# A change to a kernel

A Trainium2 kernel in Tile. Each change is traced through the code before it is run; then its result is given, and at the end why.

## The inputs

From the reference program:

~~~python
D_MODEL = 1024
BATCH = 1
SEQ = 256
DEPTH = 1
CHUNK = 64
Q_BLOCK = 128
RMS_EPS = 1e-6
ROPE_THETA = 10000.0
MAX_STREAM_OFFSET_CHUNKS = 512
DA_HEADS = 8
DA_HEAD_DIM = 64
DA_QK_WIDTH = DA_HEADS * 2 * DA_HEAD_DIM
DA_V_DIM = 2 * DA_HEAD_DIM
DA_V_WIDTH = DA_HEADS * DA_V_DIM
MLA_HEADS = 8
MLA_Q_RANK = 384
MLA_KV_RANK = 256
MLA_NOPE_DIM = 128
MLA_ROPE_DIM = 64
MLA_V_DIM = 128
MLA_QK_DIM = MLA_NOPE_DIM + MLA_ROPE_DIM
MLA_V_WIDTH = MLA_HEADS * MLA_V_DIM
IN_SPLITS = (DA_QK_WIDTH, DA_QK_WIDTH, DA_V_WIDTH, MLA_Q_RANK, MLA_KV_RANK, MLA_ROPE_DIM,
             D_MODEL, D_MODEL)
IN_COLS = sum(IN_SPLITS)
D_FF = ((8 * D_MODEL // 3 + 255) // 256) * 256
DEPTH_2 = 2
N_MIXERS = 2
N_RET_LAYERS = (DEPTH_2 + N_MIXERS - 1) // N_MIXERS
N_SB_LAYERS = DEPTH_2 // N_MIXERS
PLE_DIM = 256
D_FF_2 = 2816
FFN_RES_WEIGHT = 0.5
RET_HEADS = 4
RET_DK = D_MODEL // RET_HEADS
RET_QK = RET_HEADS * RET_DK
RET_DV = 2 * RET_DK
RET_V = RET_HEADS * RET_DV
RET_CHUNK = 128
def setup_inputs(seed=0):
    out = dict(first_inputs(seed))
    for name, value in second_inputs(seed + 1).items():
        if name != "x":
            out[name + "_2"] = value
    return out
def setup_inputs(seed=0):
    import zlib
    import numpy as np
    out = dict(_drawn_inputs(seed))
    spreads = {}
    factors = {'q_a_norm': 5.659,
     'kv_a_norm': 3.984,
     'lambda_q1': 2.746,
     'lambda_k1': 7.796,
     'lambda_q2': 8.0,
     'lambda_k2': 3.137,
     'da_subln': 4.724}
    for name, (base, spread) in spreads.items():
        noise = np.random.default_rng([zlib.crc32(name.encode()), seed]).standard_normal(out[name].shape)
        drawn = base * np.exp(spread * noise) if base else spread * noise
        out[name] = __import__('jax').numpy.asarray(drawn.astype(out[name].dtype))
    for name, factor in factors.items():
        out[name] = (out[name] * factor).astype(out[name].dtype)
    return out
~~~

## The kernel

This version passes the check below. Parts that the changes do not touch are left out, as marked.

~~~python
import math
from contextlib import ExitStack
import numpy as np
import concourse.bass as bass
import concourse.tile as tile
from concourse import mybir
from concourse._compat import with_exitstack
F32 = mybir.dt.float32
F32R = mybir.dt.float32r
I32 = mybir.dt.int32
AF = mybir.ActivationFunctionType
ALU = mybir.AluOpType
AX = mybir.AxisListType
PSUM = bass.MemoryType.PSUM
P = 128
T = 256
D = 1024
KT = D // P
FF = 2816 // P
EPS = 1e-6
GN_EPS = 1e-5
NEG = -1e30
LAMBDA_INIT = 0.8 - 0.6 * math.exp(-0.3 * 0)
DA_SCALE = 64.0**-0.5
MLA_SCALE = 192.0**-0.5
SB_SCALE = 128.0**-0.5
MAGIC = 12582912.0
C1 = 6.28125
C2 = float(np.float32(math.floor((2 * math.pi - C1) * 2**20) / 2**20))
C3 = float(np.float32(2 * math.pi - C1 - C2))
PI_IN = 3.1415925
CHUNK = 2048
SUB = 512
WB = 12
REST_AT = 7
WARM = 8
NORM_AT = {1: (2, 4), 4: (7,)}
FILL_LATENTS = (24, 28)
FILL_DA, FILL_MLA = (30, 48, 26), (8, 10, 10)
FILL_RET = (30, 40)
FILL_STICK = (10, 10, 24)
TURN_AT = 3
WCOLS = 4204 * P
HIDDEN = ((0, 4), (4, 8), (8, 12), (12, 16), (16, 20), (20, 22))
R_MIX, R_FFN, R_G2 = 0, 1, 2
V_MIX_PRE, V_MIX_POST, V_FFN_PRE, V_FFN_POST = 0, 8, 16, 24
V_QA, V_KVA, V_SUBLN, V_GN, V_G2 = 32, 35, 37, 38, 54
NV = 54 + 2 * 8 * 8
# ... lines 49 to 56 left out
    for at in (192, 448):
# ... lines 58 to 72 left out
        at = 256 * h
# ... lines 74 to 76 left out
class Weights:
    def __init__(self):
        self.parts = []
    def __call__(self, at, n=P):
        for c0, c1, hi, lo in self.parts:
            if c0 <= at and at + n <= c1:
                return hi[:, at - c0 : at - c0 + n], lo[:, at - c0 : at - c0 + n]
        raise ValueError((at, n))
class Filler:
    def __init__(self):
        self.tasks, self.done = [], set()
    def add(self, key, task, when=lambda: True):
        self.tasks.append([key, task, when, False])
    def step(self):
        for t in self.tasks:
            if t[3] or t[2]():
                t[3] = True
                try:
                    n = next(t[1])
                except StopIteration:
                    self.tasks.remove(t)
# ... lines 98 to 102 left out
    def fill(self, n):
        while n > 0:
            got = self.step()
            if not got:
                return
            n -= got
    def until(self, key):
        while key not in self.done:
            assert self.step(), (key, [t[0] for t in self.tasks])
class Build:
    def __init__(self, ctx, tc, aps):
        self.ctx, self.tc, self.nc = ctx, tc, tc.nc
        self.aps = aps
        self.plan = []
        self.at = 0
        pool = lambda name, bufs, **k: ctx.enter_context(tc.tile_pool(name=name, bufs=bufs, **k))
# ... lines 119 to 125 left out
        self.psm = pool("psm", 4, space=PSUM)
        self.psa = pool("psa", 4, space=PSUM)
        self.filler, self.behind, self.late = Filler(), None, []
        self.later = None
    def chunk(self, blocks, each=None):
# ... lines 131 to 134 left out
        r = self.raw.tile([P, CHUNK], F32, name="w_raw", tag="r")
        w = self.aps["w"][self.at : self.at + P * n].rearrange("(p n) -> p n", p=P)
        self.at += P * n
        if each is None:
            nc.sync.dma_start(r[:, :n], w)
        ends = np.cumsum([len(cols) for *_, cols in blocks]).tolist()
        pieces = -(-n // SUB)
        W, c0 = Weights(), 0
        for i in range(pieces):
            c1 = min(e for e in ends if e * pieces >= n * (i + 1))
            hi = self.hip.tile([P, SUB], F32R, name="w_hi", tag="a")
            lo = self.lop.tile([P, SUB], F32R, name="w_lo", tag="b")
            m = c1 - c0
            if each is not None:
                each(i)
                nc.sync.dma_start(r[:, c0:c1], w[:, c0:c1])
            nc.scalar.copy(hi[:, :m], r[:, c0:c1])
            nc.vector.tensor_sub(lo[:, :m], r[:, c0:c1], hi[:, :m].bitcast(F32))
            W.parts.append((c0, c1, hi, lo))
            c0 = c1
        return W
    def mm3(self, ps, w, x, start, stop):
        nc = self.nc
        mm = lambda a, b, **k: nc.tensor.matmul(ps, a, b, skip_group_check=True, **k)
        mm(w[0], x[0], start=start, stop=False)
        mm(w[0], x[1], start=False, stop=False)
        self.behind = mm(w[1], x[0], start=False, stop=stop).ins
    def mat(self, *a, **k):
        steps = self.mat_steps(*a, **k)
        while True:
            try:
                next(steps)
            except StopIteration as e:
                return e.value
    def mat_steps(self, specs, X, nk, each=None, then=None, avail=None):
        n = len(specs)
        mm = lambda *a, **k: self.nc.tensor.matmul(*a, skip_group_check=True, **k)
        ps = [self.main_ps() for _ in range(0, n, 2)]
        outs = [ps[i // 2][:, i % 2, :] for i in range(n)]
        steps = -(-nk * n * P // CHUNK)
        per = -(-nk // steps)
        for k0 in range(0, nk, per):
            ks = range(k0, min(nk, k0 + per))
            W = self.chunk([(name, lead, k, cols) for k in ks for name, lead, cols in specs], each)
            for k in ks:
                while avail is not None and avail() <= k:
                    yield 0
                hi, lo = X[0][:, k, :], X[1][:, k, :]
                w = [W(((k - k0) * n + i) * P) for i in range(n)]
                for i in range(n):
                    mm(outs[i], w[i][0], hi, start=k == 0 and i % 2 == 0, stop=False)
                    mm(outs[i], w[i][1], hi, start=False, stop=False)
                for i in range(n):
                    self.behind = mm(outs[i], w[i][0], lo, start=False, stop=k == nk - 1).ins
                if then is not None and k in NORM_AT[n]:
                    next(then, None)
                yield 3 * n
        return ps
    def columns(self, name, X, nk, first):
        spec = lambda m: (name, (0,), range(m * P, (m + 1) * P))
        for m in range(4):
            yield m, first[m // 2][:, m % 2, :]
        per = max(1, CHUNK // (nk * P))
        for m in range(4, KT):
            i = (m - 4) % per
            if i == 0:
                W = self.chunk([(*spec(x)[:2], k, spec(x)[2]) for x in range(m, m + per) for k in range(nk)])
            ps = self.main_ps()[:, 0, :]
            for k in range(nk):
                x = (X[0][:, k, :], X[1][:, k, :])
                self.mm3(ps, W((i * nk + k) * P), x, k == 0, k == nk - 1)
            yield m, ps
    def tokens(self, parts, X, nk, banks, groups, before=(None, None)):
        width = sum(len(cols) for *_, cols in parts)
        starts = np.cumsum([0] + [len(cols) for *_, cols in parts]).tolist()
        per = CHUNK // width
        for g in groups:
            at = {}
            for i in range(0, len(g), per):
                W = self.chunk([(name, lead, k, cols) for k in g[i : i + per] for name, lead, cols in parts])
                at.update({k: (W, x * width) for x, k in enumerate(g[i : i + per])})
            for b in range(2):
                if g is groups[0] and before[b] is not None:
                    before[b]()
                left = len(parts) * len(g)
                for j, (*_, cols) in enumerate(parts):
                    for k in g:
# ... lines 222 to 225 left out
                        if left == TURN_AT:
                            self.turn_at = self.behind
                yield b, g is groups[-1]
    def banks(self, pool, tag, n=512):
        return [[pool.tile([P, 512], F32, name="ps", tag=tag)[:, :n] for _ in range(2)] for _ in range(2)]
    def split(self, src, hi, lo, scale=None):
        nc = self.nc
        if scale is None:
            nc.scalar.copy(hi, src)
            nc.vector.tensor_sub(lo, src, hi.bitcast(F32))
        else:
            nc.scalar.activation(hi, src, AF.Copy, scale=scale)
            nc.vector.scalar_tensor_tensor(lo, src, scale, hi.bitcast(F32), op0=ALU.mult, op1=ALU.subtract)
    def sumsq(self, n, tile):
        nc = self.nc
        ss = self.psa.tile([P, 2], F32, name="ss", tag="a")
        acc = self.tmp.tile([P, T], F32, name="acc", tag="acc", bufs=1)
        for i in range(n):
            src = tile(i)
            sq = acc if i == 0 else self.tmp.tile([P, T], F32, name="sq", tag="sq")
            nc.scalar.activation(sq, src, AF.Square)
            if i:
                nc.gpsimd.tensor_add(acc, acc, sq)
            yield i, src
        for b in range(2):
            nc.tensor.matmul(
                ss[:, b : b + 1], acc[:, b * P : (b + 1) * P], self.ones[:, 0:1],
                start=b == 0, stop=b == 1, skip_group_check=True,
            )
        self.ss = ss
    def power(self, v, n):
        r = self.sm.tile([P, n], F32, name="r", tag=f"r{n}", bufs=4)
        self.nc.gpsimd.tensor_tensor(r, v, self.mhalf[:, :n], op=ALU.pow)
        return r
    def rstd(self, n, scale=1.0):
        v = self.sm.tile([P, 2], F32, name="v", tag="v")
        self.nc.vector.tensor_scalar(v, self.ss, scale / n, EPS, op0=ALU.mult, op1=ALU.add)
        return self.power(v, 2)
    def bcast(self, r):
        nc = self.nc
        rb = self.psa.tile([P, T], F32, name="rb", tag="a")
        for b in range(2):
            nc.tensor.matmul(
                rb[:, b * P : (b + 1) * P], r[:, b : b + 1].to_broadcast([P, P]), self.ident, start=True, stop=True
            )
        return rb
    def bcast_sb(self, r, tag, out=None):
        rb = self.bcast(r)
        if out is None:
            out = self.sm.tile([P, T], F32, name="rbs", tag=tag, bufs=1)
        self.nc.scalar.copy(out, rb)
        return out
    def halves(self):
        return [self.act.tile([P, KT, T], F32R, name=f"x_{x}", tag=f"x{x}") for x in ("hi", "lo")]
    def prenorm(self, g):
        nc = self.nc
        hi, lo = self.halves()
        pieces = iter(range(KT))
        def each(_):
            i = next(pieces)
            if i == REST_AT:
                self.loads()
            if i >= KT // 2:
                return
            k = 2 * i
            at = slice(k * P, (k + 2) * P)
            nc.sync.dma_start(self.h[:, :, at], self.aps["x"].rearrange("p (b d) -> p b d", b=2)[:, :, at])
            pt = self.psa.tile([P, 2, T], F32, name="xt", tag="a")
            for i in range(2):
                for b in range(2):
                    src = self.h[:, b, (k + i) * P : (k + i + 1) * P]
                    nc.tensor.transpose(pt[:, i, b * P : (b + 1) * P], src, self.ident)
            for i in range(2):
                gk = g[:, k + i : k + i + 1]
                if k + i == 0:
                    nc.vector.tensor_scalar_mul(hi[:, k, :], pt[:, i, :], gk)
                else:
                    nc.scalar.activation(hi[:, k + i, :], pt[:, i, :], AF.Copy, scale=gk)
            for i in range(2):
                self.last = nc.vector.scalar_tensor_tensor(
                    lo[:, k + i, :], pt[:, i, :], g[:, k + i : k + i + 1], hi[:, k + i, :].bitcast(F32),
                    op0=ALU.mult, op1=ALU.subtract,
                ).ins
        def rest():
            self.r = self.sm.tile([P, 2], F32, name="R", tag="R")
            for b in range(2):
                self.norm(b, self.r, 1.0)
            yield
            with self.at_pe():
                rb = self.bcast(self.r)
            self.rbs = self.sm.tile([P, T], F32, name="rbs", tag="rbs", bufs=1)
            nc.scalar.copy(self.rbs, rb)
        return (hi, lo), rest(), each
    def rms(self, sums, c):
        v = self.sm.tile([P, 1], F32, name="v1", tag="v1")
        self.nc.vector.tensor_scalar(v, sums[:, 0:1], sums[:, 1:2], c * EPS, op0=ALU.add, op1=ALU.add)
        return self.power(v, 1)
    def end_tile(self, name, n):
        pool, tag = self.ends[name] if isinstance(self.ends, dict) else (self.ends, name)
        return pool.tile([P, n], F32, name=name, tag=tag)
    def square(self, src, out, scale):
        sq = self.tmp.tile([P, 512], F32, name="sq", tag="sq")
        self.nc.scalar.activation(sq, src, AF.Square, scale=scale, accum_out=out)
    def residual(self, b, srcs, gains, c, scale):
        nc = self.nc
        with self.urgent():
            s = self.sm.tile([P, 2], F32, name="s2", tag="s2")
            og = self.end_tile("og", D).rearrange("p (j n) -> p j n", j=2)
            for j, src in enumerate(srcs):
                self.square(src, s[:, j : j + 1], math.sqrt(c / D) / scale)
                if j:
                    r = self.rms(s, c)
                nc.vector.tensor_mul(og[:, j, :], src, gains[:, j * 512 : (j + 1) * 512])
            if scale != 1.0:
                r1, r = r, self.sm.tile([P, 1], F32, name="r1", tag="r1s")
# ... lines 341 to 344 left out
    def features(self, b, X, g, R, c):
        nc = self.nc
        with self.urgent():
            tiles = []
            for j in range(2):
                pt = self.psa.tile([P, 4, P], F32, name="xt", tag="a")
                with self.tc.issue_after(self.turn_at):
                    for i in range(4):
                        k = 4 * j + i
                        nc.tensor.transpose(pt[:, i, :], self.h[:, b, k * P : (k + 1) * P], self.ident)
                tiles += [(4 * j + i, pt[:, i, :]) for i in range(4)]
            half = lambda x, k: X[x][:, k, b * P : (b + 1) * P]
            for k, t in tiles:
                a = nc.scalar.activation(half(0, k), t, AF.Copy, scale=g[:, k : k + 1])
            for k, t in tiles:
                v = nc.vector.scalar_tensor_tensor(
                    half(1, k), t, g[:, k : k + 1], half(0, k).bitcast(F32), op0=ALU.mult, op1=ALU.subtract
                )
        self.late.append(lambda: self.behind_tiles(a.ins, v.ins, lambda: self.norm(b, R, c)))
        if b and self.later is not None:
            self.late.append(lambda f=self.later: self.behind_tiles(a.ins, v.ins, f))
            self.later = None
    def behind_tiles(self, a, v, f):
        with self.tc.issue_after(a), self.tc.issue_after(v):
            f()
    def norm(self, b, R, c):
        s = self.sm.tile([P, 2], F32, name="s2", tag="s2")
        for j in range(2):
            self.square(self.h[:, b, j * 512 : (j + 1) * 512], s[:, j : j + 1], math.sqrt(c / D))
        self.nc.gpsimd.tensor_copy(R[:, b : b + 1], self.rms(s, c))
    def settle(self):
        while self.late:
            self.late.pop(0)()
    def next_stage(self, g, c=1.0):
        X = self.halves()
        R = self.sm.tile([P, 2], F32, name="R", tag="R")
        return X, R, [lambda b=b: self.features(b, X, g, R, c) for b in range(2)]
    def gain_row(self, i):
        t = self.end_tile("gr", D)
        self.nc.gpsimd.dma_start(t, self.aps["rows"][i : i + 1, :].to_broadcast([P, D]))
        return t
    def end_stage(self, name, lead, Y, nk, row, c=1.0, first=None, pend=()):
        gains = self.gain_row(row)
        half = lambda j: (name, lead, range(j * 512, (j + 1) * 512))
        if first is None:
            parts, tail = [half(0), half(1)], 4
            banks = self.banks(self.psm, "m")
        else:
            parts, tail = [half(1)], 8
            new = [self.main_ps() for _ in range(2)]
            banks = [[t.rearrange("p a t -> p (a t)")] for t in new]
        per = CHUNK // (512 * len(parts))
        ks = list(range(nk))
        groups = [ks[i : min(i + per, nk - tail)] for i in range(0, nk - tail, per)] + [ks[nk - tail :]]
        pend = list(pend)
        for b, done in self.tokens(parts, Y, nk, banks, groups):
            while pend:
                pend.pop(0)()
            if done:
                self.residual(b, [first[b], banks[b][0]] if first else banks[b], gains, c, 1.0)
    def vec(self, at, n):
        return self.vecs[:, at : at + n]
    def scaled(self, at, n, c):
        t = self.const.tile([P, n], F32, name=f"g{at}", tag=f"g{at}")
        self.nc.vector.tensor_scalar_mul(t, self.vec(at, n), c)
        return t
    def setup(self):
        nc, const, aps = self.nc, self.const, self.aps
        self.h = self.act.tile([P, 2, D], F32, name="h", tag="h")
        self.h0 = self.h.rearrange("p b d -> p (b d)").rearrange("p (k t) -> p k t", k=KT)
        self.vecs = const.tile([P, NV], F32, name="vecs")
        self.kc = const.tile([P, NK], F32, name="kc")
        nc.scalar.dma_start(self.kc[:, :P], aps["kc"][:, :P])
        nc.scalar.dma_start(self.vecs[:, :KT], aps["vecs"][:, :KT])
        self.pos = self.tmp.tile([P, T], I32, name="pos", tag="s")
        self.lam = self.tmp.tile([P, 4 * 64], F32, name="lam", tag="s")
        self.ident = self.kc[:, K_ID : K_ID + P]
        self.ones = const.tile([P, P], F32, name="ones")
        nc.vector.memset(self.ones, 1.0)
        dummy = self.psa.tile([P, P], F32, name="dummy", tag="a")
        for _ in range(WARM):
            nc.tensor.matmul(dummy, self.ones, self.ones, start=True, stop=True)
        self.mhalf = const.tile([P, 2], F32, name="mhalf")
        nc.vector.memset(self.mhalf, -0.5)
    def loads(self):
        nc, aps = self.nc, self.aps
        nc.sync.dma_start(self.kc[:, P:], aps["kc"][:, P:])
        nc.sync.dma_start(self.pos, aps["pos1"].to_broadcast([P, T]))
        nc.sync.dma_start(self.vecs[:, KT:], aps["vecs"][:, KT:])
        nc.sync.dma_start(self.lam, aps["lam"].to_broadcast([P, 4 * 64]))
    def setup_more(self):
        nc, const, aps = self.nc, self.const, self.aps
        mk = self.tmp.tile([1, 4 * P], F32, name="mk", tag="sq")
        nc.gpsimd.dma_start(mk, aps["mk"])
        masks = self.rounded(const, "masks", mk)
        self.q0, self.k1 = masks[:, 0:P], masks[:, P:]
        self.cos1, self.sin1 = self.rope_table("1", self.pos, self.kc[:, K_F1 : K_F1 + 1], const)
        lt = self.lam
        pr = self.tmp.tile([P, 2, 64], F32, name="pr", tag="a")
        l4 = lt.rearrange("p (a b) -> p a b", a=4)
        nc.vector.tensor_mul(pr, l4[:, 0:2, :], l4[:, 2:4, :])
        sm = self.sm.tile([P, 2], F32, name="lsum", tag="v")
        nc.vector.tensor_reduce(sm, pr, axis=AX.X, op=ALU.add)
        le = self.sm.tile([P, 2], F32, name="lexp", tag="v")
        with self.tc.issue_after(self.last_sin):
            nc.scalar.activation(le, sm, AF.Exp)
        self.nlam = const.tile([P, 1], F32, name="nlam")
        nc.vector.tensor_sub(self.nlam, le[:, 1:2], le[:, 0:1])
        nc.vector.tensor_scalar_add(self.nlam, self.nlam, -LAMBDA_INIT)
    def rounded(self, pool, name, src):
        t = pool.tile(list(src.shape), F32R, name=name)
        self.nc.vector.tensor_copy(t, src)
        return t
    def rope_table(self, n, pos, freq, pool):
        nc, tmp = self.nc, self.tmp
        V = nc.vector
        t = lambda tag: tmp.tile([P, T], F32, name=f"t{tag}", tag=tag)
# ... lines 462 to 476 left out
        for name, x in (("cos", m), ("sin", ang)):
            out.append(pool.tile([P, T], F32, name=f"{name}{n}", tag=name))
            self.last_sin = nc.scalar.activation(out[-1], x, AF.Sin).ins
        return out
    def rope_scaled(self, c, s, rb, pool, tag):
        nc = self.nc
        cr, sr = [pool.tile([P, T], F32, name=x, tag=x + tag, bufs=1) for x in ("cr", "sr")]
        nc.vector.tensor_mul(cr, c, rb)
        nc.vector.tensor_mul(sr, s, rb)
        return cr, sr
    def rope(self, ps, cs, out, stack=False):
# ... lines 488 to 490 left out
        t1 = self.ph.tile([P, 2, T], F32, name="t1", tag="ra")
        t2 = self.ph.tile([P, 2, T], F32, name="t2", tag="rb")
        nc.vector.tensor_mul(t1, ps, wide(c))
        nc.vector.tensor_mul(t2, ps, wide(s))
        if not stack:
            nc.vector.tensor_sub(out[:, 0, :], t1[:, 0, :], t2[:, 1, :])
            nc.vector.tensor_add(out[:, 1, :], t1[:, 1, :], t2[:, 0, :])
            return
        x2 = self.ph.tile([P, T], F32, name="x2", tag="rc")
        nc.vector.tensor_add(x2, t1[:, 1, :], t2[:, 0, :])
        nc.vector.tensor_sub(out, wide(t1[:, 0, :]), wide(t2[:, 1, :]))
        for g in range(4):
            to = 32 * (g ^ 1)
            nc.sync.dma_start(out[to : to + 32, g % 2, :], x2[32 * g : 32 * g + 32, :])
    def main_ps(self):
        return self.psm.tile([P, 2, T], F32, name="ps", tag="m")
    def ffn(self, X, R, before, names, lead, row, c):
        nc = self.nc
        gate, up, down = names
        A = [self.big.tile([P, FF, T], F32R, name=f"a_{x}", tag=f"a{x}") for x in ("hi", "lo")]
        pend = []
        def hidden(m0, m1, b, banks):
            n = (m1 - m0) * P
            s = self.big.tile([P, 512], F32, name="s", tag="s", bufs=2)[:, :n]
            a = self.big.tile([P, 512], F32, name="a", tag="a", bufs=2)[:, :n]
            nc.scalar.activation(s, banks[0], AF.Silu, scale=R[:, b : b + 1])
            nc.vector.scalar_tensor_tensor(a, banks[1], R[:, b : b + 1], s, op0=ALU.mult, op1=ALU.mult)
            def turned():
                pt = self.psa.tile([P, 4, P], F32, name="at", tag="a")[:, : m1 - m0, :]
                for i in range(m1 - m0):
                    nc.tensor.transpose(pt[:, i, :], a[:, i * P : (i + 1) * P], self.ident)
                self.split(pt, *[t[:, m0:m1, b * P : (b + 1) * P] for t in A])
            pend.append(turned)
        for m0, m1 in HIDDEN:
            n = (m1 - m0) * P
# ... lines 526 to 535 left out
        with self.tc.tile_pool(name="ends", bufs=1) as self.ends:
            self.end_stage(down, lead, A, FF, row, c, pend=pend)
    def scores(self, Ss, parts):
        mm = self.nc.tensor.matmul
        with self.at_pe():
            for S in Ss:
                mm(S, self.q0, self.k1, start=True, stop=False, skip_group_check=True)
            for b in range(2):
                at = slice(0, P) if b == 0 else slice(P, 3 * P)
                qs, ks = slice(b * P, (b + 1) * P), slice(0, (b + 1) * P)
                for n in range(len(parts[0])):
                    for S, qk in zip(Ss, parts):
                        q, k = qk[n]
                        mm(S[:, at], q[:, qs], k[:, ks], start=False, stop=n == len(parts[0]) - 1, skip_group_check=True)
    def softmax(self, Ss, scale):
        nc = self.nc
        n = len(Ss)
        cols = (slice(0, P), slice(P, 3 * P))
        mx = self.sm.tile([P, 4], F32, name="mx", tag="mx", bufs=3)
        for e, S in enumerate(Ss):
            for b in range(2):
                nc.vector.tensor_reduce(mx[:, 2 * e + b : 2 * e + b + 1], S[:, cols[b]], axis=AX.X, op=ALU.max)
        nm = self.sm.tile([P, 4], F32, name="nm", tag="nm", bufs=3)
        nc.vector.tensor_scalar_mul(nm[:, : 2 * n], mx[:, : 2 * n], -scale)
        p = self.ph.tile([P, 2, 3 * P], F32, name="p", tag="p", bufs=2)
        sums = self.sm.tile([P, 4], F32, name="sums", tag="sums")
        for e, S in enumerate(Ss):
            for b in range(2):
                i = slice(2 * e + b, 2 * e + b + 1)
                nc.scalar.activation(
                    p[:, e, cols[b]], S[:, cols[b]], AF.Exp, bias=nm[:, i], scale=scale, accum_out=sums[:, i]
                )
        rs = self.sm.tile([P, 4], F32, name="rs", tag="rs")
        nc.vector.reciprocal(rs[:, : 2 * n], sums[:, : 2 * n])
        return p, rs
    def transposed(self, p):
        nc = self.nc
        pt = self.psa.tile([P, 3 * P], F32, name="pt", tag="a")
        with self.at_pe():
            for b in range(3):
                nc.tensor.transpose(pt[:, b * P : (b + 1) * P], p[:, b * P : (b + 1) * P], self.ident)
        out = self.ph.tile([P, 3 * P], F32, name="pts", tag="pts", bufs=2)
        nc.scalar.copy(out, pt)
        return out
    def values(self, v, p):
        mm = self.nc.tensor.matmul
        o = self.psa.tile([P, T], F32, name="o", tag="a")
        with self.at_pe():
            mm(o, v[:, 0, :], p[:, 0 : 2 * P], start=True, stop=False, skip_group_check=True)
            mm(o[:, P:], v[:, 1, :], p[:, 2 * P :], start=False, stop=True, skip_group_check=True)
        return o
    def token_steps(self, name, lead, X, nk, cols, avail=None):
        ps = [self.main_ps().rearrange("p a t -> p (a t)") for _ in range(2)]
        for k0 in range(0, nk, 4):
            ks = range(k0, min(nk, k0 + 4))
            W = self.chunk([(name, lead, k, cols) for k in ks])
            for j, k in enumerate(ks):
                while avail is not None and avail() <= k:
                    yield 0
                for b in range(2):
                    x = tuple(t[:, k, b * P : (b + 1) * P] for t in X)
                    self.mm3(ps[b], x, W(j * 512, 512), k == 0, k == nk - 1)
                yield 12
        return ps
    def urgent(self):
        return self.tc.high_priority(100)
    def at_pe(self):
        return self.tc.issue_after(self.behind)
    def values_out(self, v, c, r, pss):
        for b, ps in enumerate(pss):
            self.nc.vector.tensor_scalar_mul(v[:, b, c * 512 : (c + 1) * 512], ps, r[:, b : b + 1])
    def first(self):
        nc, tc = self.nc, self.tc
        X, rest, each = self.prenorm(self.vec(V_MIX_PRE, 8))
        with tc.tile_pool(name="mix", bufs=1) as mix:
            self.ph = mix
            merged = self.mixer(mix, X, rest, each)
            self.ends = {"og": (mix, "oa_h"), "gr": (mix, "ta")}
            self.end_stage("w_o", (0,), merged, KT, R_MIX)
        return self.next_stage(self.vec(V_FFN_PRE, 8))
    def mixer(self, mix, X, rest, each):
        nc = self.nc
        w_in = lambda c0: ("w_in", (0,), range(c0, c0 + P))
        wide = lambda a, n: a[:, None, :].to_broadcast([P, n, T])
        order = (0, 2, 1, 3)
        tile = lambda name, tag=None, bufs=None, dt=F32, n=2: mix.tile([P, n, T], dt, name=name, tag=tag or name, bufs=bufs)
        ta, tb = tile("ta", n=KT), self.h0
        zt = tb
        z4 = self.mat([w_in(3072 + i * P) for i in range(4)], X, KT, each=each)
        def then():
            after = self.last
            next(rest)
            yield
            next(rest, None)
            with self.tc.issue_after(after):
                self.setup_more()
        (z5,) = self.mat([w_in(3072 + 4 * P)], X, KT, then=then())
        r, rbs = self.r, self.rbs
        for i in range(2):
            nc.vector.tensor_mul(zt[:, 2 * i : 2 * i + 2, :], z4[i], wide(rbs, 2))
        nc.vector.tensor_mul(zt[:, 4, :], z5[:, 0, :], rbs)
        cr1 = self.rope_scaled(self.cos1, self.sin1, rbs, mix, "1")
        kr = tile("kr")
        def latent(at, n, gv, tag):
            hi, lo = [tile(f"{tag}_{x}", dt=F32R, n=n) for x in "hl"]
            def part(k):
                self.split(zt[:, at + k, :], hi[:, k, :], lo[:, k, :], self.vec(gv + k, 1))
                return zt[:, at + k, :]
            for _ in self.sumsq(n, part):
                pass
            return (hi, lo), self.rstd(n * P)
        oa = [tile(f"oa_{x}", dt=F32R, n=KT) for x in "hl"]
        va = mix.tile([P, 2, D], F32, name="va", tag="va")
        gsub = self.scaled(V_SUBLN, 1, 1.0 - LAMBDA_INIT)
        F = self.filler = Filler()
        proj, S, T_, V = {}, {}, {}, {}
        count = {"S": 0, "V": 0, "O": 0}
        def da_values(c):
            cols = range(2048 + c * 512, 2048 + (c + 1) * 512)
            self.values_out(va, c, r, (yield from self.token_steps("w_in", (0,), X, KT, cols)))
        def gates(dst, c0, m):
            ps = (yield from self.mat_steps([w_in(c0 + i * P) for i in (m, m + 1)], X, KT))[0]
            z = self.tmp.tile([P, 2, T], F32, name="z", tag="gu")
            nc.vector.tensor_mul(z, ps, wide(rbs, 2))
            nc.scalar.activation(dst[:, m : m + 2, :], z, AF.Tanh, scale=0.5)
        def da_proj(j):
            half = lambda base, o: ("w_in", (0,), [base + (4 * j + s) * 64 + o + i for s in order for i in range(32)])
            ps = yield from self.mat_steps([half(base, o) for base in (0, 1024) for o in (0, 32)], X, KT)
            proj[j] = tile("q", "q", 2), tile("k", "k", 2)
            for x in range(2):
                self.rope(ps[x], cr1, proj[j][x], True)
        def da_scores(h):
            q, k = proj[h // 2]
            Ss = [self.psa.tile([P, 3 * P], F32, name="S", tag="a") for _ in range(2)]
# ... lines 670 to 672 left out
            nc.vector.tensor_scalar_mul(rs[:, 2:4], rs[:, 2:4], self.nlam)
            for b, c in enumerate((slice(0, P), slice(P, 3 * P))):
                nc.vector.tensor_scalar_mul(p[:, 0, c], p[:, 0, c], rs[:, b : b + 1])
                nc.vector.scalar_tensor_tensor(
# ... lines 677 to 679 left out
        def da_out(h, pt):
            o = self.psa.tile([P, 2, P], F32, name="o", tag="a")
            v = va[:, :, h * P : (h + 1) * P]
            with self.at_pe():
                for b, i, j in ((0, 0, 0), (1, 1, 0), (1, 2, 1)):
                    nc.tensor.matmul(o[:, b, :], pt[:, i * P : (i + 1) * P], v[:, j, :], start=j == 0, stop=j == b)
            oo = self.ph.tile([P, 2, P], F32, name="oo", tag="oo", bufs=2)
            v = self.sm.tile([P, 2], F32, name="vs", tag="vs")
            for b in range(2):
                sq = self.ph.tile([P, P], F32, name="sq2", tag="sq2", bufs=2)
                nc.scalar.activation(sq, o[:, b, :], AF.Square, accum_out=v[:, b : b + 1])
            v2 = self.sm.tile([P, 2], F32, name="v2", tag="v2")
# ... lines 692 to 696 left out
        def da_features(h, oo):
            pt = self.psa.tile([P, T], F32, name="ot", tag="a")
            with self.at_pe():
                for b in range(2):
                    nc.tensor.transpose(pt[:, b * P : (b + 1) * P], oo[:, b, :], self.ident)
            self.split(pt, oa[0][:, h, :], oa[1][:, h, :], gsub)
        vb = mix.tile([P, 2, D], F32, name="vb", tag="vb")
        ob, qr = [], {}
        def mla_key():
            cols = [("w_in", (0,), [c0 + i % 32 for i in range(P)]) for c0 in (3712, 3744)]
            self.rope((yield from self.mat_steps(cols, X, KT))[0], cr1, kr, True)
        def mla_rope(t):
            half = lambda o: ("w_uq", (0,), [(4 * t + h) * 192 + 128 + o + i for h in order for i in range(32)])
            ps = (yield from self.mat_steps([half(0), half(32)], CQ, 3))[0]
            qr[t] = tile("qr", f"qr{t}")
            self.rope(ps, crq, qr[t], True)
        def mla_values(c):
            cols = [(4 * c + h) * 256 + 128 + i for h in range(4) for i in range(P)]
            self.values_out(vb, c, rkv, (yield from self.token_steps("w_ukv", (0,), CKV, 2, cols)))
        def mla_proj(j):
            out = []
            for name, width, nk, XX, rr, tag in (("w_uq", 192, 3, CQ, rq, "q"), ("w_ukv", 256, 2, CKV, rkvb, "k")):
                cols = [range(h * width, h * width + P) for h in (2 * j, 2 * j + 1)]
                ps = (yield from self.mat_steps([(name, (0,), c) for c in cols], XX, nk))[0]
                out.append(tile(tag, tag, 2))
                nc.vector.tensor_mul(out[-1], ps, wide(rr, 2))
            proj[4 + j] = out
        def mla_scores(h):
            q, k = proj[4 + h // 2]
            i, base = h % 4 // 2, 64 * (h % 2)
            Ss = [self.psa.tile([P, 3 * P], F32, name="S", tag="a")]
            rows = slice(base, base + 64)
            self.scores(Ss, [[(q[:, h % 2, :], k[:, h % 2, :]), (qr[h // 4][rows, i, :], kr[rows, i, :])]])
            p, rs = self.softmax(Ss, MLA_SCALE)
            for b, c in enumerate((slice(0, P), slice(P, 3 * P))):
                nc.vector.tensor_scalar_mul(p[:, 0, c], p[:, 0, c], rs[:, b : b + 1])
            return p
        def mla_out(h, pt):
            if not ob:
                ob[:] = [self.act.tile([P, KT, T], F32R, name=f"ob_{x}", tag=f"x{x}") for x in ("hi", "lo")]
            o = self.values(vb[:, :, h * P : (h + 1) * P], pt)
            self.split(o, ob[0][:, h, :], ob[1][:, h, :])
        def proj_a(m):
            cols = [("w_proj_a", (0,), range(x * P, (x + 1) * P)) for x in range(m, m + 4)]
            ps = yield from self.mat_steps(cols, oa, KT)
            for x in range(2):
                g = ta[:, m + 2 * x : m + 2 * x + 2, :]
                nc.vector.scalar_tensor_tensor(g, g, 1.0, ps[x], op0=ALU.add, op1=ALU.mult)
        first_b = []
        def proj_b():
            while not ob:
                yield 0
            cols = [("w_proj_b", (0,), range(x * P, (x + 1) * P)) for x in range(4)]
            first_b.extend((yield from self.mat_steps(cols, ob, KT, avail=lambda: count["V"] - 8)))
        F.add("p0", da_proj(0))
        F.add("va0", da_values(0))
# ... lines 753 to 760 left out
        rkvb = self.bcast_sb(rkv, "ckv")
        crq = self.rope_scaled(self.cos1, self.sin1, rq, mix, "q")
        g = iter([gates(d, c0, m) for d, c0 in ((ta, 3776), (tb, 4800)) for m in range(0, KT, 2)])
        pair = lambda j: lambda: count["S"] >= 2 * (j - 1)
# ... lines 765 to 775 left out
        for i in range(8):
            F.add(f"g{i}", next(g))
        for m in (0, 4):
            F.add("pa", proj_a(m), lambda: count["O"] == 8)
        F.add("pb", proj_b())
        def scores(h):
            F.until(f"p{h // 2}")
            if h >= 8:
                F.until("kr")
                F.until(f"r{(h - 8) // 4}")
            with self.urgent():
                S[h] = da_scores(h) if h < 8 else mla_scores(h - 8)
            count["S"] += 1
# ... lines 789 to 813 left out
        mhi, mlo = [mix.tile([P, KT, T], F32R, name=f"m_{x}", tag=t) for x, t in (("h", "va"), ("l", "vb"))]
        for m, ps in self.columns("w_proj_b", ob, KT, first_b):
            t = self.tmp.tile([P, T], F32, name="t", tag="t")
            nc.vector.scalar_tensor_tensor(t, tb[:, m, :], 1.0, ps, op0=ALU.add, op1=ALU.mult)
            t2 = self.tmp.tile([P, T], F32, name="mt", tag="a")
# ... lines 819 to 822 left out
    def retention(self, X, R, before, row):
        tc = self.tc
        with tc.tile_pool(name="ret_u", bufs=1) as up:
            u = [up.tile([P, 16, T], F32R, name=f"u_{x}") for x in "hl"]
            with tc.tile_pool(name="ret", bufs=1) as rt:
                self.ph = rt
                first = self.ret_heads(rt, X, R, before, u)
            with tc.tile_pool(name="ends", bufs=1) as self.ends:
                self.end_stage("ret_w_out_2", (0,), u, 16, row, first=first)
    def first_half(self, name, Y, nk, avail):
        return (yield from self.token_steps(name, (0,), Y, nk, range(512), avail))
    def ret_heads(self, rt, X, R, before, u):
        nc = self.nc
        spec = lambda c0: ("ret_w_in_2", (0,), range(c0, c0 + P))
        F = self.filler = Filler()
        qk, v, sg, s, on = {}, {}, {}, {}, {}
        count = {"T": 0}
        def turned(h, ps):
            qk[h] = [rt.tile([P, 2, T], F32, name=x, tag=x, bufs=2) for x in "qk"]
            for x in range(2):
                self.rope(ps[x], turn, qk[h][x])
        def proj(h):
            cols = [spec(base + h * 256 + o) for base in (0, 1024) for o in (0, P)]
            turned(h, (yield from self.mat_steps(cols, X, KT)))
        def vcols(h):
            return range(2048 + h * 512, 2048 + (h + 1) * 512)
        def values(h):
            values_out(h, (yield from self.token_steps("ret_w_in_2", (0,), X, KT, vcols(h))))
        def values_out(h, ps):
            v[h] = [rt.tile([P, 2, 512], F32R, name=f"v_{x}", tag=f"v_{x}", bufs=2) for x in "hl"]
            for b, p in enumerate(ps):
                self.split(p, v[h][0][:, b, :], v[h][1][:, b, :], R[:, b : b + 1])
        def gate(h):
            cols = range(4096 + h * 512, 4096 + (h + 1) * 512)
            ps = yield from self.token_steps("ret_w_in_2", (0,), X, KT, cols)
            sg[h] = rt.tile([P, 2, 512], F32, name="sg", tag="sg")
            for b in range(2):
                nc.scalar.activation(sg[h][:, b, :], ps[b], AF.Silu, scale=R[:, b : b + 1])
        def gated(h):
            for b in range(2):
                nc.vector.tensor_mul(on[h][:, b, :], on[h][:, b, :], sg[h][:, b, :])
        first = []
        def out_first():
            first.extend((yield from self.first_half("ret_w_out_2", u, 16, lambda: count["T"])))
        def scores(h):
            q, k = qk[h]
            S = self.psa.tile([P, 3 * P], F32, name="S", tag="a")
# ... lines 870 to 875 left out
            kd = rt.tile([P, 256], F32, name="kd", tag="kd")
            nc.gpsimd.dma_start(kd, self.aps["kd"][:, 256 * h : 256 * h + 256])
            w = rt.tile([P, 3 * P], F32, name="s_", tag="p")
            nc.vector.tensor_mul(w[:, 0 : 2 * P], S[:, 0 : 2 * P], kd)
            nc.vector.tensor_mul(w[:, 2 * P :], S[:, 2 * P :], kd[:, 0:P])
            s[h] = [rt.tile([P, 3 * P], F32R, name=f"p_{x}", tag=f"p{x}", bufs=2) for x in "hl"]
            self.split(w, *s[h])
        def outputs(h):
            on[h] = rt.tile([P, 2, 512], F32, name="on", tag="on")
            os_, mv = [], self.sm.tile([P, 2, 2], F32, name="mv", tag="mv")
            sl = lambda t, i: t[:, i * P : (i + 1) * P]
            behind = self.behind
            for b in range(2):
                o = self.psa.tile([P, 512], F32, name="o", tag="a")
# ... lines 890 to 894 left out
                st = self.sm.tile([P, 6], F32, name="st", tag="st")
# ... lines 896 to 898 left out
            vv = self.sm.tile([P, 2], F32, name="vv", tag="v")
# ... lines 900 to 905 left out
        def features(h, i):
            pt = self.psa.tile([P, T], F32, name="ot", tag="a")
            with self.at_pe():
                for b in range(2):
                    nc.tensor.transpose(pt[:, b * P : (b + 1) * P], on[h][:, b, i * P : (i + 1) * P], self.ident)
            c = V_GN + 4 * h + i
            self.split(pt, u[0][:, 4 * h + i, :], u[1][:, 4 * h + i, :], self.vec(c, 1))
            count["T"] += 1
        v0 = [self.main_ps().rearrange("p a t -> p (a t)") for _ in range(2)]
        parts, groups = [("ret_w_in_2", (0,), vcols(0))], [list(range(KT))]
        for _ in self.tokens(parts, X, KT, [[p] for p in v0], groups, before):
# ... lines 917 to 945 left out
    def stick(self, X, R, before, row):
        nc, tc = self.nc, self.tc
        spec = lambda c0: ("sb_w_in_2", (0,), range(c0, c0 + P))
        with tc.tile_pool(name="stick", bufs=1) as sp:
            self.ph = sp
            ks = sp.tile([P, NKS], F32, name="ks")
# ... lines 952 to 957 left out
            v = sp.tile([P, 2, D], F32, name="v")
            oT = [sp.tile([P, KT, T], F32R, name=f"o_{x}") for x in "hl"]
            W3 = 3 * P
            wide3 = lambda name, bufs=2, dt=F32: sp.tile([P, W3], dt, name=name, tag=name, bufs=bufs)
            F = self.filler = Filler()
            qk, z, count = {}, {}, {"V": 0}
            def proj(h):
                ps = yield from self.mat_steps([spec(base + h * P) for base in (0, 1024)], X, KT)
                qk[h] = scaled(ps[0])
            first = []
            def out_first():
                first.extend((yield from self.first_half("sb_w_out_2", oT, KT, lambda: count["V"])))
            def scaled(p):
                out = sp.tile([P, 2, T], F32, name="qk", tag="qk", bufs=3)
                nc.vector.tensor_mul(out, p, self.rbs[:, None, :].to_broadcast([P, 2, T]))
                return out
            def scores(h):
                q = qk[h]
                S = self.psa.tile([P, W3], F32, name="S", tag="a")
# ... lines 977 to 992 left out
            def sums(h):
                zs, lhi, llo = z[h]
                c = self.psa.tile([P, W3], F32, name="c", tag="a")
# ... lines 996 to 1007 left out
            def outputs(h):
                o = self.values(v[:, :, h * P : (h + 1) * P], z[h][0])
                self.split(o, oT[0][:, h, :], oT[1][:, h, :])
                count["V"] += 1
# ... lines 1012 to 1040 left out
            with tc.tile_pool(name="ends", bufs=1) as self.ends:
                self.end_stage("sb_w_out_2", (0,), oT, KT, row, first=first)
    def embed_in(self, i):
        pt = self.tmp.tile([P, SUB], F32, name="pt", tag="sq")
        self.nc.gpsimd.dma_start(pt, self.aps["pT"][:, i * 2 * T : (i + 1) * 2 * T])
        self.split(pt, *self.pe)
    def embed(self, i, e):
        nc = self.nc
        hi, lo = [t.rearrange("p (k t) -> p k t", k=2) for t in self.pe]
        parts = [("ple_w_proj_2", (i,), range(j * 512, (j + 1) * 512)) for j in range(2)]
        banks = self.banks(self.psa, "a")
        for b, _ in self.tokens(parts, (hi, lo), 2, banks, [[0, 1]]):
            for j in range(2):
                nc.scalar.copy(e[:, b, j * 512 : (j + 1) * 512], banks[b][j])
    def ple(self, i, X, R, before, e, row, out=None):
        with self.tc.tile_pool(name="ends", bufs=1) as self.ends:
            self.ple_gate(i, X, R, before, e, row, out)
    def ple_gate(self, i, X, R, before, e, row, out):
# ... lines 1059 to 1063 left out
        for b, done in self.tokens(parts, X, KT, banks, groups, before):
# ... lines 1065 to 1067 left out
            with self.urgent():
                ys = []
                for j in range(2):
                    z = self.ends.tile([P, 512], F32, name="z", tag="z", bufs=2)
# ... lines 1072 to 1080 left out
    def run(self):
# ... lines 1082 to 1086 left out
        with tc.tile_pool(name="big0", bufs=1) as self.big:
# ... lines 1088 to 1090 left out
        p_halves = self.ctx.enter_context(tc.tile_pool(name="p_halves", bufs=1))
        self.pe = [p_halves.tile([P, SUB], F32R, name=f"pe_{x}") for x in "hl"]
        pos = self.tmp.tile([P, T], I32, name="pos", tag="s")
        self.nc.gpsimd.dma_start(pos, self.aps["pos2"].to_broadcast([P, T]))
        self.table2 = self.rope_table("2", pos, self.kc[:, K_F2 : K_F2 + 1], self.const)
        for i in range(2):
            with tc.tile_pool(name=f"big{i}a", bufs=1) as self.big:
# ... lines 1098 to 1101 left out
            with tc.tile_pool(name=f"emb{i}", bufs=1) as emb:
                e = emb.tile([P, 2, D], F32, name="e")
                self.embed(i, e)
                with tc.tile_pool(name=f"big{i}b", bufs=1) as self.big:
# ... lines 1106 to 1108 left out
@with_exitstack
def two_blocks(ctx, tc, aps):
    b = Build(ctx, tc, aps)
    b.run()
    return b.plan
def laid_out(plan, inputs):
    flat = np.empty(WCOLS * P, np.float32)
    at = 0
# ... lines 1117 to 1130 left out
def kernel(**inputs):
# ... lines 1132 to 1154 left out
    aps = {
        k: nc.dram_tensor(f"in_{k}", v.shape, mybir.dt.from_np(v.dtype), kind="ExternalInput").ap()
        for k, v in arrays.items()
    }
    aps["w"] = nc.dram_tensor("in_w", (WCOLS * P,), F32, kind="ExternalInput").ap()
    aps["out"] = nc.dram_tensor("out_0", (P, KT * T), F32, kind="ExternalOutput").ap()
# ... lines 1161 to 1167 left out
~~~

## The check

Each version is built for the chip and then run in the instruction-level simulator with its race detector on. The run must end, and the outputs must be finite and agree with the reference within bounds. A version can fail by a data race, a semaphore race, a deadlock, NaN or inf, wrong values, a read of memory that it has not written, or a refusal by the build. The simulator fills memory that was never written with NaN and refuses most reads of bytes that still belong to an earlier tile. Tile gives a tile its slot at its first write; tiles of one tag take their slots in the order in which the code first writes them, while other ready work may be reordered; a deadlock over slots is found when the kernel is built.

## Change 1, to the kernel above

~~~diff
--- before.py
+++ after.py
@@ -33,8 +33,7 @@
 SUB = 512
 WB = 12
 REST_AT = 7
-WARM = 8
-NORM_AT = {1: (2, 4), 4: (7,)}
+WARM = (8, 5)
 FILL_LATENTS = (24, 28)
 FILL_DA, FILL_MLA = (30, 48, 26), (8, 10, 10)
 FILL_RET = (30, 40)
@@ -186,8 +185,8 @@
                     mm(outs[i], w[i][1], hi, start=False, stop=False)
                 for i in range(n):
                     self.behind = mm(outs[i], w[i][0], lo, start=False, stop=k == nk - 1).ins
-                if then is not None and k in NORM_AT[n]:
-                    next(then, None)
+                if then is not None:
+                    then(k)
                 yield 3 * n
         return ps
     def columns(self, name, X, nk, first):
@@ -285,16 +284,20 @@
             i = next(pieces)
             if i == REST_AT:
                 self.loads()
-            if i >= KT // 2:
-                return
-            k = 2 * i
-            at = slice(k * P, (k + 2) * P)
-            nc.sync.dma_start(self.h[:, :, at], self.aps["x"].rearrange("p (b d) -> p b d", b=2)[:, :, at])
+            if i % 2 == 0:
+                at = slice(i * P, (i + 2) * P)
+                nc.sync.dma_start(self.h[:, :, at], self.aps["x"].rearrange("p (b d) -> p b d", b=2)[:, :, at])
+                if i == 0:
+                    turned(0)
+        def turned(k):
             pt = self.psa.tile([P, 2, T], F32, name="xt", tag="a")
             for i in range(2):
                 for b in range(2):
                     src = self.h[:, b, (k + i) * P : (k + i + 1) * P]
-                    nc.tensor.transpose(pt[:, i, b * P : (b + 1) * P], src, self.ident)
+                    self.behind = nc.tensor.transpose(pt[:, i, b * P : (b + 1) * P], src, self.ident).ins
+            if k == 0:
+                with self.at_pe():
+                    self.dummies(WARM[1])
             for i in range(2):
                 gk = g[:, k + i : k + i + 1]
                 if k + i == 0:
@@ -306,6 +309,10 @@
                     lo[:, k + i, :], pt[:, i, :], g[:, k + i : k + i + 1], hi[:, k + i, :].bitcast(F32),
                     op0=ALU.mult, op1=ALU.subtract,
                 ).ins
+        def behind(k):
+            if k % 2 == 0 and k + 2 < KT:
+                with self.at_pe(), self.urgent():
+                    turned(k + 2)
         def rest():
             self.r = self.sm.tile([P, 2], F32, name="R", tag="R")
             for b in range(2):
@@ -315,7 +322,7 @@
                 rb = self.bcast(self.r)
             self.rbs = self.sm.tile([P, T], F32, name="rbs", tag="rbs", bufs=1)
             nc.scalar.copy(self.rbs, rb)
-        return (hi, lo), rest(), each
+        return (hi, lo), rest(), each, behind
     def rms(self, sums, c):
         v = self.sm.tile([P, 1], F32, name="v1", tag="v1")
         self.nc.vector.tensor_scalar(v, sums[:, 0:1], sums[:, 1:2], c * EPS, op0=ALU.add, op1=ALU.add)
@@ -421,11 +428,13 @@
         self.ident = self.kc[:, K_ID : K_ID + P]
         self.ones = const.tile([P, P], F32, name="ones")
         nc.vector.memset(self.ones, 1.0)
-        dummy = self.psa.tile([P, P], F32, name="dummy", tag="a")
-        for _ in range(WARM):
-            nc.tensor.matmul(dummy, self.ones, self.ones, start=True, stop=True)
+        self.dummies(WARM[0])
         self.mhalf = const.tile([P, 2], F32, name="mhalf")
         nc.vector.memset(self.mhalf, -0.5)
+    def dummies(self, n):
+        dummy = self.psa.tile([P, P], F32, name="dummy", tag="a")
+        for _ in range(n):
+            self.nc.tensor.matmul(dummy, self.ones, self.ones, start=True, stop=True)
     def loads(self):
         nc, aps = self.nc, self.aps
         nc.sync.dma_start(self.kc[:, P:], aps["kc"][:, P:])
@@ -606,14 +615,14 @@
             self.nc.vector.tensor_scalar_mul(v[:, b, c * 512 : (c + 1) * 512], ps, r[:, b : b + 1])
     def first(self):
         nc, tc = self.nc, self.tc
-        X, rest, each = self.prenorm(self.vec(V_MIX_PRE, 8))
+        X, rest, *opening = self.prenorm(self.vec(V_MIX_PRE, 8))
         with tc.tile_pool(name="mix", bufs=1) as mix:
             self.ph = mix
-            merged = self.mixer(mix, X, rest, each)
+            merged = self.mixer(mix, X, rest, *opening)
             self.ends = {"og": (mix, "oa_h"), "gr": (mix, "ta")}
             self.end_stage("w_o", (0,), merged, KT, R_MIX)
         return self.next_stage(self.vec(V_FFN_PRE, 8))
-    def mixer(self, mix, X, rest, each):
+    def mixer(self, mix, X, rest, each, behind):
         nc = self.nc
         w_in = lambda c0: ("w_in", (0,), range(c0, c0 + P))
         wide = lambda a, n: a[:, None, :].to_broadcast([P, n, T])
@@ -621,15 +630,15 @@
         tile = lambda name, tag=None, bufs=None, dt=F32, n=2: mix.tile([P, n, T], dt, name=name, tag=tag or name, bufs=bufs)
         ta, tb = tile("ta", n=KT), self.h0
         zt = tb
-        z4 = self.mat([w_in(3072 + i * P) for i in range(4)], X, KT, each=each)
-        def then():
-            after = self.last
-            next(rest)
-            yield
-            next(rest, None)
-            with self.tc.issue_after(after):
-                self.setup_more()
-        (z5,) = self.mat([w_in(3072 + 4 * P)], X, KT, then=then())
+        z4 = self.mat([w_in(3072 + i * P) for i in range(4)], X, KT, each=each, then=behind)
+        def then(k):
+            if k == 2:
+                next(rest)
+            elif k == 4:
+                next(rest, None)
+                with self.tc.issue_after(self.last):
+                    self.setup_more()
+        (z5,) = self.mat([w_in(3072 + 4 * P)], X, KT, then=then)
         r, rbs = self.r, self.rbs
         for i in range(2):
             nc.vector.tensor_mul(zt[:, 2 * i : 2 * i + 2, :], z4[i], wide(rbs, 2))
~~~

### Trace

1. The diff, hunk by hunk.
   - Constants: `WARM = 8` becomes `(8, 5)`, and `NORM_AT` goes.
   - `mat_steps`: `then` is now called as `then(k)` after every k, instead of being a generator advanced at listed k.
   - `prenorm.each`: the x DMA into `self.h` moves from pieces 0..3 (two feature tiles each) to the even pieces 0, 2, 4, 6. Piece 0 also calls `turned(0)`.
   - New `turned(k)`: four transposes into a psa tile `xt` (tag "a", 2 x 256 fp32 = 2048 bytes, one bank), then writes of `hi`/`lo` at k and k+1. For k == 0 it adds five dummy matmuls.
   - New `behind(k)`: calls `turned(k + 2)` for even k, under `at_pe` and `urgent`. `prenorm` returns it as a fourth value.
   - `setup`: the warm-up moves into `dummies(n)`, one psa tile per call.
   - `first`/`mixer`: the extra value is passed along, z4 gets `then=behind`, and z5 gets a plain function on k.

2. Warm-up and names. `dummies` is a method of `Build`, and `setup` calls it after `nc.vector.memset(self.ones, 1.0)`. Operands are SBUF fp32 and the output is a [P, P] fp32 PSUM tile, which is legal for TensorE. In `first`, `X, rest, *opening` puts `each` and `behind` in a list, and `mixer(mix, X, rest, *opening)` fills both parameters. The parameter `behind` is local and does not hide `self.behind`. Names are sound.

3. Does `turned(0)` use `self.behind` before it is an instruction? The transposes assign `self.behind = ....ins`, and only then does `with self.at_pe(): self.dummies(WARM[1])` run. On this path `at_pe` is entered with the fourth transpose. For later calls `behind(k)` enters `at_pe` with the last matmul of step k, already traced. Each edge points from earlier to later work, so there is no cycle here.

4. psa slots: four of tag "a". First writes go dummy, xt(0), dummy, xt(2), xt(4), xt(6), then `rb`. The dummies have no reader and can be released after their matmuls. Each xt is released once its hi and lo reads end. The fifth first write needs the first dummy's slot, whose users all precede it. No slot deadlock follows.

5. PSUM bits in `xt` and dummy. Each transpose writes its own 128 fp32 columns and nothing accumulates across them. The Trainium skill's page on PSUM says that clearing `has_written` leaves the data, so a later transpose in the same bank does not destroy an earlier one's columns. Each dummy uses `start=True`, and its tile is never read. This closes.

6. The z5 callback. One spec gives n = 1 and 8 * 1 * 128 = 1024 columns, so `steps` = 1 and `per` = 8. k runs 0..7. At k = 2, `next(rest)` runs the two norms up to the `yield`; at k = 4, `next(rest, None)` makes `self.rbs` and `setup_more` follows. These are the removed `(2, 4)` points. `self.last` is set by `turned(6)`, if that call happens in z4. By 4 + 2 = 6 < 8 it does, at k = 4.

7. Which piece of which chunk runs when in z4? Four specs, nk = 8: `steps = -(-nk * n * P // CHUNK)` = 4096 / 2048 = 2 and `per = -(-nk // steps)` = 4. So z4 has two chunks, k0 = 0 and k0 = 4. In `chunk`, n = 4 k * 4 specs * 128 = 2048 columns, and `pieces = -(-n // SUB)` = 4. `each(i)` is called four times per chunk. The `pieces` iterator in `prenorm` gives 0, 1, 2, 3 in the first chunk and 4, 5, 6, 7 in the second. Some opening lines of `chunk` are left out, but its piece loop and the call `each(i)` are printed.

8. The order by hand, first chunk.
   - piece 0: DMA of `h[:, :, 0:256]`, then `turned(0)` reads columns 0..255 of both b. Written before read.
   - piece 1: no x work.
   - piece 2: DMA of `h[:, :, 256:512]`.
   - piece 3: none.
   - Then the k loop. k = 0: matmuls on `X[:, 0, :]`, written by `turned(0)`. `then(0)` calls `turned(2)`, which reads h columns 256..511, written at piece 2. Good.
   - k = 1: matmuls on feature 1; `then(1)` does nothing as 1 % 2 != 0.
   - k = 2: matmuls on feature 2, written by `turned(2)`. Then `then(2)`: 2 % 2 == 0 and 4 < 8, so `turned(4)`.

9. What does `turned(4)` read? `src = self.h[:, b, (k + i) * P : (k + i + 1) * P]` with k = 4, i = 0, 1: columns 512..767 of each b. Who wrote them? The only x load traced before this is in `each`, `at = slice(i * P, (i + 2) * P)` at even i; columns 512..767 belong to i = 4. Piece 4 is the first piece of the second chunk, called by `W = self.chunk(...)` at k0 = 4. That call comes after k = 2 and k = 3 of the first chunk have been traced.

10. Could another write have filled them? In the code before the change, pieces 0..3 loaded all eight feature tiles (k = 2i), all in the first chunk, so later reads were covered. Now the first chunk loads only columns 0..511. `setup` only creates `self.h` and its view `h0`; its printed lines write `kc`, `vecs`, `ones` and `mhalf`. `zt = tb` is the same storage but is first written after z5. `mat` simply drains `mat_steps` and does not run a chunk ahead. Tile derives dependencies from the order in which instructions are traced, so the transposes at k = 2 get no wait on the piece-4 DMA. That DMA, traced later, is the one made to wait for the transposes (write after read). The read therefore happens first on every schedule.

11. The remaining call, `turned(6)` at k = 4: the second chunk's pieces 4..7 are traced before k = 4, and piece 6 loads columns 768..1023. This one is correct. Only features 4 and 5 are affected: `hi`/`lo` at k = 4, 5 are computed from the unwritten bytes and used by z4 at k = 4 and 5 and by every later projection of X. No later `turned` rewrites them. NaN in the simulator's fill would spread through all of these products, but the read comes before any of them.

12. Remaining places. `loads()` still fires at piece 7, and `self.pos`, `self.lam` and the rest of `vecs` are consumed only later, from z5's k = 4 on. `turned(2)` to `turned(6)` take gains from `vecs[:, :8]`, loaded in `setup`. Other callers of `then` in the left-out lines cannot be checked, and the verdict does not need them.

13. Weighing. The warm-up, slots, edges and callback protocol hold. The certain fault is `turned(4)` at k = 2 transposing h columns 512..767 one chunk before their DMA is issued. It is met early and on every schedule. The expected result is a read of never-written memory, with NaN as its further consequence.

Verdict before the run: it reads memory that it has not written, or goes out of bounds (chance of passing: 3 in 100).

### Result

The version produced NaN or inf.

~~~text
NonfiniteError: xt_193 has 32768 nan elements, 100%
~~~

## Trying a fix

Step 9 found it: `turned(4)`, called at k = 2, transposes h columns 512..767 before piece 4 loads them. The 32768 elements of `xt_193`, 100% NaN, are one P by T half of `xt`, 128 * 256. That load must be traced within the first chunk.

~~~diff
--- before.py
+++ after.py
@@ -285,6 +285,7 @@
             if i == REST_AT:
                 self.loads()
-            if i % 2 == 0:
-                at = slice(i * P, (i + 2) * P)
+            if i in (0, 2, 3, 6):
+                k = i + i % 2
+                at = slice(k * P, (k + 2) * P)
                 nc.sync.dma_start(self.h[:, :, at], self.aps["x"].rearrange("p (b d) -> p b d", b=2)[:, :, at])
                 if i == 0:
~~~

Pieces 0, 2, 3 and 6 now load feature pairs 0, 2, 4 and 6. The first three are traced before the first chunk's k loop, and pair 6 before k = 4, so each `turned` call follows its load. No tile or slot is added, and the transposes stay behind the matmuls. The remaining risk is an ordering fault among the urgent transposes that the NaN hid; the printed lines show none. Chance of passing: 90 in 100.

The patched version passed the check.

The pass confirms the load order: columns 512..767 now come at piece 3, so `turned(4)` finds them written. The first chunk is not the only place for that load, as "must" above had it: any place traced before the callback at k = 2 would do. The pass says nothing of a chip, where the patched version was not run. The patch cures the fault and gives up only the even spacing of the x loads, since that one load moves a piece earlier, into the first chunk. The callbacks behind the matmuls, the later load of columns 768..1023 and the second warm-up stay.

## Why change 1 failed

Tile takes dependencies from the order in which instructions are traced: a read traced before a load gets no wait on it, and the load waits for the read instead. Before the change, each piece that loaded a part of x transposed that same part in the same call, so no chunk boundary could come between them.

A chip would be harmed too (not run): the transposes would take whatever those bytes held, and features 4 and 5 would be wrong.

The trace in hindsight. The cause was right, and steps 7 to 10 decided it: second-chunk piece 4 comes after the k = 2 callback.

One statement missed how it would surface. Step 13: "The expected result is a read of never-written memory, with NaN as its further consequence". The run let the read of `self.h` through and reported NaN in `xt`.

Recounted, the other numbers hold: `per` = 4, two z4 chunks, four pieces each, 1024 columns for z5. The pass of the patched version supports the slot, edge and callback steps in the simulator only. Step 12 set aside callers in left-out lines. No second fault showed.

To carry over. When a load is spread over the pieces of weight chunks while its consumer moves to a per-k callback, list both in trace order across the chunk boundary. Check that the columns each callback reads were loaded by a DMA traced before it.
